# A change to a kernel

A Trainium2 kernel in raw Bass. Each change is traced through the code before it is run; then its result is given, and at the end why.

## The inputs

From the reference program:

~~~python
D_MODEL = 1024
BATCH = 1
SEQ = 512
DEPTH = 2
HG_HEADS = 4
HG_DK = 128
HG_DV = 128
HG_WIDTH = HG_HEADS * HG_DK
HG_CHUNK = 16
HG_F_MIN = 1e-6
S5_WIDTH = 512
S5_GROUP = 16
S5_GROUPS = S5_WIDTH // S5_GROUP
S5_STATE = 64
RET_HEADS = 4
RET_DK = 128
RET_DV = 128
RET_WIDTH = RET_HEADS * RET_DK
RET_CHUNK = 128
ROPE_BASE = 10000.0
N_BRANCH = 3
MIX_WIDTH = HG_WIDTH + S5_WIDTH + RET_WIDTH
IN_COLS = 4 * HG_WIDTH + S5_WIDTH + 4 * RET_WIDTH + N_BRANCH * D_MODEL
MEM_LEN = 256
XA_HEADS = 4
XA_DH = D_MODEL // XA_HEADS
PEER_HEADS = 8
PEER_NKEYS = 128
PEER_EXPERTS = PEER_NKEYS * PEER_NKEYS
PEER_DQ = 256
PEER_DH = PEER_DQ // 2
PEER_TOPK = 16
PEER_BLOCK = 128
EPS = 1e-6
F32 = jnp.float32
kernel_name = 'hybrid_hgrn2_s5_retnet_peer_block'
~~~

The reference program's inputs, by name, type and shape:

~~~text
x: float32 [1, 512, 1024]
mem: float32 [1, 256, 1024]
positions: int32 [1, 512]
norm_mix: float32 [2, 1024]
w_in: float32 [2, 1024, 7680]
b_gate: float32 [2, 3072]
hgrn_lb: float32 [2, 512]
hgrn_norm: float32 [2, 512]
s5_lambda_re: float32 [2, 32, 64]
s5_lambda_im: float32 [2, 32, 64]
s5_log_step: float32 [2, 32]
s5_b_re: float32 [2, 32, 64, 16]
s5_b_im: float32 [2, 32, 64, 16]
s5_c_re: float32 [2, 32, 16, 64]
s5_c_im: float32 [2, 32, 16, 64]
s5_d: float32 [2, 512]
s5_w_glu: float32 [2, 512, 512]
s5_b_glu: float32 [2, 512]
w_branch: float32 [2, 1536, 1024]
w_out: float32 [2, 1024, 1024]
norm_cross: float32 [2, 1024]
norm_mem: float32 [2, 1024]
xa_wq: float32 [2, 1024, 1024]
xa_wkv: float32 [2, 1024, 2048]
xa_wo: float32 [2, 1024, 1024]
norm_ffn: float32 [2, 1024]
peer_wq: float32 [2, 1024, 2048]
peer_keys: float32 [2, 8, 2, 128, 128]
peer_u: float32 [2, 16384, 1024]
peer_v: float32 [2, 16384, 1024]
norm_final: float32 [1024]
~~~

## The kernel

This version passes the check below. Parts that the changes do not touch are left out, as marked.

~~~python
import itertools
from contextlib import ExitStack, contextmanager
import numpy as np
import concourse.bass as bass
from concourse import mybir
P = 128
D = 1024
T = 512
L = 2
TB = T // P
KD = D // P
W = 512
H = 4
MEM = 256
MB = MEM // P
# ... lines 16 to 19 left out
SLOTS = PH * TOPK
# ... lines 21 to 34 left out
AX = mybir.AxisListType.X
# ... lines 36 to 49 left out
HC = H * TB
_serial = itertools.count()
_pool = []
def buffer(nc, name, shape, dtype):
    return nc.sbuf_tensor(f"{name}_{next(_serial)}", shape, dtype)
@contextmanager
def stage(nc, *names, weights=None):
    assert len(names) <= len(_pool)
    yield dict(zip(names, _pool))
    with nc.Block() as block:
# ... lines 60 to 67 stand in the diff
    for c in range(TB):
        row = h * TB + c
        mm = nc.tensor.matmul(bank, m.one_col[:, HC - 1 - row:2 * HC - 1 - row], x[:, c * P:(c + 1) * P], start=(row == 0), stop=(row == HC - 1))
    return mm
def spread_head(nc, m, bank, rows, h):
    for c in range(TB):
        row = h * TB + c
        mm = nc.tensor.matmul(bank[:, c * P:(c + 1) * P], m.ident[0:HC, row:row + 1].broadcast_to([HC, P]), rows, start=True, stop=True)
    return mm
class SsmTables:
# ... lines 78 to 105 left out
    def link(self, ins):
        self.then(ins)
        self.settle()
# ... lines 109 to 121 left out
class Weights:
    def __init__(self, m, raw, turn, n, src, depth=KD):
        self.raw, self.arrived, self.n, self.src = [x[:, 0:depth, :] for x in raw], m.weights_in[turn % 2], n, src
    def load(self, sp, t, p):
        sp.dma_start(self.raw[p].rearrange("p k n -> p (k n)"), self.src(t)).then_inc(self.arrived[p], 16)
# ... lines 127 to 131 left out
class Linear:
    def __init__(self, nc, ctx, s, kind, weights, act, nb, N, psum, norm=None):
        self.nc, self.s, self.kind, self.n, self.weights, self.norm = nc, s, kind, weights.n, weights, norm
        self.act, self.nb, self.N, self.ps = act, nb, N, psum
        self.raw, self.ready = weights.raw, weights.arrived
        self.hi = [ctx.enter_context(buffer(nc, f"w_hi{i}", [P, KD * P], F32R)) for i in range(2)]
        self.lo = [ctx.enter_context(buffer(nc, f"w_lo{i}", [P, KD * P], F32R)) for i in range(2)]
    def unit_of(self, p, q):
        return self.raw[p][:, :, q * P:(q + 1) * P] if self.kind == "fm" else self.raw[p][:, 2 * q:2 * q + 2, :]
    def shaped(self, x):
        return x[:].rearrange("p (k n) -> p k n", n=P if self.kind == "fm" else W)
    def arrivals(self, t, p, first):
        return 16 if first else (t - p) * 8 + 16
    def first_loads(self, sp):
        raw, src = self.raw[0], self.weights.src(0).rearrange("p (k n) -> p k n", n=W)
        sp.dma_start(raw[:, :, 0:P], src[:, :, 0:P]).then_inc(self.s["first_unit"], 16)
        sp.dma_start(raw[:, :, P:], src[:, :, P:]).then_inc(self.ready[0], 16)
        self.weights.load(sp, 1, 1)
    def sync(self, sp, following=None, behind=None):
        def load(t, p, first):
            if not first:
                sp.wait_ge(self.s["lo_done"], (t - 1) * 4)
                self.weights.load(sp, t, p)
            if behind is not None and t >= 2:
                behind(sp, t - 2)
# ... lines 157 to 169 left out
    def unit(self, pe, t, p, first, q):
# ... lines 171 to 173 left out
        w_hi, w_lo = self.shaped(self.hi[q % 2]), self.shaped(self.lo[q % 2])
        if self.kind == "fm":
# ... lines 176 to 178 left out
            for x, (w, a) in enumerate(three):
                for k in range(KD):
                    if self.norm is not None and (t, q, x) == (0, 0, 0):
                        pe.wait_ge(self.s["norm_lo"], KD + k + 1)
# ... lines 183 to 193 left out
        mm.then_inc(self.s["unit_mm"], 1)
    def high(self, a, t, p, first, q):
        if self.norm is not None and t == 0 and q < 2:
            a.wait_ge(self.s["first_unit"] if q == 0 else self.ready[0], 16)
        elif q == 0:
            a.wait_ge(self.ready[p], self.arrivals(t, p, first))
        if not (first and p == 0 and q < 2):
            a.wait_ge(self.s["unit_mm"], t * 4 + q - 1)
        a.copy(self.shaped(self.hi[q % 2]), self.unit_of(p, q)).then_inc(self.s["hi_done"], 1)
    def low(self, v, t, p, first, q):
        v.wait_ge(self.s["hi_done"], t * 4 + q + 1)
        v.tensor_tensor(self.shaped(self.lo[q % 2]), self.unit_of(p, q), self.shaped(self.hi[q % 2]).bitcast(F32),
                        ALU.subtract).then_inc(self.s["lo_done"], 1)
    def block_out(self, eng, t, p, b, copy):
        eng.wait_ge(self.s["unit_mm"], t * 4 + (b + 1 if self.kind == "fm" else 4))
        bank = b if self.kind == "fm" else 4 * p + b
        copy(t, b, self.ps[:, bank, 0:self.N]).then_inc(self.s["evac_done"], 1)
# ... lines 211 to 224 left out
    def scalar(self, a, copy=None, beside=None):
# ... lines 226 to 234 left out
    def vector(self, v, copy=None, beside=None):
# ... lines 236 to 271 left out
            def _(sp):
                for dst, src in loads:
                    sp.dma_start(dst, src).then_inc(s["loaded"], 16)
            @block.vector
            def _(v):
                st = Steps(v, s["dve_step"])
# ... lines 278 to 295 left out
            def _(a):
                a.wait_ge(s["angles_ready"], 1)
                a.activation(m.sin[:], red[:], ACT.Sin).then_inc(s["trig_ready"], 1)
                a.activation(m.cos[:], cred[:], ACT.Sin).then_inc(s["trig_ready"], 1)
                a.activation(lbs[:, 0, :], lbs[:, 0, :], ACT.Exp).then_inc(s["trig_ready"], 1)
                a.activation(lbs[:, 1, :], lbs[:, 1, :], ACT.Exp).then_inc(s["trig_ready"], 1)
class Norm:
    SEMS = ("sumsq", "sumsq_v", "mean_made", "root", "inverse", "scaled", "turned", "norm_hi", "norm_lo")
    HALF = 2 * P
    def __init__(self, nc, ctx, m, s, src, nblk, gains, dsts, psum):
        self.nc, self.m, self.s, self.src, self.nblk, self.psum = nc, m, s, src, nblk, psum
# ... lines 307 to 311 left out
    def squares(self, a):
        for b in range(0, self.nblk, 2):
            a.activation(self.xn[:, b, :], self.src[:, b, :], ACT.Square, accum_out=self.ss[:, b:b + 1]).then_inc(self.s["sumsq"], 1)
        a.activation(self.idle[:], self.m.ones[:, 0:1], ACT.Sqrt)
        a.wait_ge(self.s["mean_made"], 1)
        a.activation(self.rs[:, 0:self.nblk], self.ms[:, 0:self.nblk], ACT.Sqrt).then_inc(self.s["root"], 1)
    def scales(self, v):
        s, n = self.s, self.nblk
        for b in range(1, n, 2):
            v.scalar_tensor_tensor(self.xn[:, b, :], self.src[:, b, :], 1.0, self.src[:, b, :], ALU.mult, ALU.mult,
                                   accum_out=self.ss[:, b:b + 1]).then_inc(s["sumsq_v"], 1)
# ... lines 323 to 343 left out
    def highs(self, a):
        for i, (half, k, gain, (d_hi, d_lo)) in enumerate(self.outs):
            a.wait_ge(self.s["turned"], half * 4 + min(k, 3) + 1)
            if k >= 4:
                a.wait_ge(self.s["norm_lo"], i - i % self.each - 3 * self.each)
            a.activation(d_hi[:, k, self.columns(half)], self.place(half, k), ACT.Copy, scale=gain[:, k:k + 1]).then_inc(self.s["norm_hi"], 1)
    def lows(self, v):
        for i, (half, k, gain, (d_hi, d_lo)) in enumerate(self.outs):
            v.wait_ge(self.s["norm_hi"], i - i % self.each + self.each)
            v.scalar_tensor_tensor(d_lo[:, k, self.columns(half)], self.place(half, k), gain[:, k:k + 1], d_hi[:, k, self.columns(half)].bitcast(F32),
                                   ALU.mult, ALU.subtract).then_inc(self.s["norm_lo"], 1)
def norm_stage(nc, m, src, nblk, gains, dsts, psum, weights):
    with ExitStack() as ctx, stage(nc, *Norm.SEMS) as s:
        norm = Norm(nc, ctx, m, s, src, nblk, gains, dsts, psum)
        with nc.Block() as block:
            @block.sync
            def _(sp):
                weights.start(sp)
            @block.scalar
            def _(a):
                norm.squares(a)
                norm.highs(a)
            @block.vector
            def _(v):
                norm.scales(v)
                norm.lows(v)
            block.tensor(norm.turns)
def normed_stage(nc, m, gain, weights, act, psum, copy, following=None, ahead=None):
    with ExitStack() as ctx, stage(nc, *LINEAR_SEMS, *Norm.SEMS, "first_unit", weights=weights) as s:
        norm = Norm(nc, ctx, m, s, m.X, TB, [gain], [act], psum)
# ... lines 374 to 376 left out
            def _(sp):
                lin.first_loads(sp)
                if ahead is not None:
                    ahead(sp)
                lin.sync(sp, following)
            @block.tensor
            def _(pe):
                norm.turns(pe)
                lin.tensor(pe)
            @block.scalar
            def _(a):
                norm.squares(a)
                lin.high(a, 0, 0, True, 0)
                norm.highs(a)
                lin.scalar(a, copy)
            @block.vector
            def _(v):
                norm.scales(v)
                lin.low(v, 0, 0, True, 0)
                norm.lows(v)
                lin.vector(v)
def linear_stage(nc, kind, weights, act, nb, N, psum, copy, on="scalar", following=None):
# ... lines 399 to 410 left out
        sb = lambda n, sh, dt=F32: ctx.enter_context(buffer(nc, n, sh, dt))
# ... lines 412 to 423 left out
            def _(sp):
                sp.dma_start(masks[:], io["c_masks"]).then_inc(s["masks_in"], 16)
# ... lines 426 to 460 left out
                st = Steps(v, s["dve_step"])
# ... lines 462 to 553 left out
        sb = lambda n, sh, dt=F32: ctx.enter_context(buffer(nc, n, sh, dt))
# ... lines 555 to 562 left out
            def _(sp):
                sp.dma_start(dmat[:], io["c_dmat"]).then_inc(s["dmat_in"], 16)
                for n, (part, rest) in enumerate(tabs.parts(m.tables_dram[l])):
                    sp.dma_start(part, rest).then_inc(s["tables_in"], 16)
                sp.wait_ge(s["tables_in"], 16 * (n + 1))
# ... lines 568 to 579 left out
                        nc.tensor.matmul(psum[:, n % 4, 0:T - c * P], k[:, h, c * P:(c + 1) * P], q[:, h, c * P:], start=True, stop=True).then_inc(s["score_mm"], 1)
# ... lines 581 to 612 left out
            def _(pool):
                pool.memset(tabs.pc[:, :, 0:J5 - 1, :], 0.0).then_inc(s["zeros"], 1)
                for n, (x, h) in enumerate(rows):
                    pool.wait_ge(s["swapped"], n + 1)
                    pool.tensor_tensor(x[:, h, :], x[:, h, :], m.cos[:], ALU.mult).then_inc(s["times_cos"], 1)
            @block.vector
            def _(v):
                st = Steps(v, s["dve_step"])
# ... lines 621 to 656 left out
    SEMS = ("bc_in", "table_step", "dt_in", "exp_in", "exp_done", "sin_in", "sin_done", "tab_in", "tab_done", "table_made", "table_out")
    def __init__(self, m, io, l, tabs, bc, scratch, s, sb):
        self.m, self.io, self.l, self.tabs, self.bc, self.scratch, self.s = m, io, l, tabs, bc, scratch, s
        self.sm = m.small[:, l, :]
        self.nvec = sb("nvec", [P, N5])
        self.t = sb("t5", [P, 18 + J5, G5])
        self.pr, self.pi = sb("pr", [P, J5 + 1, G5]), sb("pi", [P, J5 + 1, G5])
# ... lines 664 to 669 left out
    def load(self, sp):
        sp.dma_start(self.bc[:].rearrange("p a g c -> p (a g c)"), tile_at(self.io["s5_bc"], self.l)).then_inc(self.s["bc_in"], 16)
        sp.dma_start(self.nvec[:], self.io["c_nvec"]).then_inc(self.s["bc_in"], 16)
# ... lines 673 to 695 left out
        a.activation(self.r8, self.u1, ACT.Exp, scale=float(J5)).then_inc(self.s["exp_done"], 1)
    def turns(self, a):
        a.wait_ge(self.s["sin_in"], 1)
        a.activation(self.aim, self.red, ACT.Sin).then_inc(self.s["sin_done"], 1)
        a.activation(self.are, self.cred, ACT.Sin).then_inc(self.s["sin_done"], 1)
# ... lines 701 to 720 left out
        st = self.st = Steps(v, s["table_step"])
# ... lines 722 to 739 left out
        s, tabs, bc, st = self.s, self.tabs, self.bc, self.st
# ... lines 741 to 855 left out
def ssm_stage(nc, m, sm, tabs, u, work, spare, rows, w_glu, psum):
    with ExitStack() as ctx, stage(nc, "dve_step", "rows_mm", "sorted_even", "sorted_odd", "turn_mm", "turn_copied", "w_mm", "w_copied",
# ... lines 858 to 860 left out
        sb = lambda n, sh, dt=F32: ctx.enter_context(buffer(nc, n, sh, dt))
        PER = 8
        NB = G5 // PER
        HALF = J5 // 2
# ... lines 865 to 954 left out
                def out(b):
                    pe.wait_ge(s["yt_copied"], 2 * b + 2)
                    if b >= 2:
                        pe.wait_ge(s["out_copied"], b - 1)
                    for j in range(J5):
                        mm = nc.tensor.transpose(psum[:, 6 + b % 2, j * N5:(j + 1) * N5], y64[:, j, b * P:(b + 1) * P], m.ident[0:N5, 0:N5])
                    mm.then_inc(s["out_mm"], 1)
# ... lines 962 to 1000 left out
                st = Steps(v, s["dve_step"])
# ... lines 1002 to 1034 left out
def glu_stage(nc, m, w, y, out, sm, psum, weights, gates):
    with stage(nc, "mm_done", "sig_done", "out_done") as s:
        c0 = COL["b_glu"][0]
        with nc.Block() as block:
            @block.sync
            def _(sp):
                weights.start(sp)
                for br in range(3):
                    sp.dma_start(gates[:, br * KD:(br + 1) * KD, :].rearrange("p (t b) n -> p t (b n)", t=2),
                                 m.rest_dram[2 * br:2 * br + 2].rearrange("t p n -> p t n")).then_inc(m.gates_in[br], 16)
            @block.tensor
            def _(pe):
                for b in range(4):
                    for k in range(4):
                        mm = nc.tensor.matmul(psum[:, b, :], w[:, k, b * P:(b + 1) * P], y[:, k, :], start=(k == 0), stop=(k == 3))
                    mm.then_inc(s["mm_done"], 1)
            @block.scalar
            def _(a):
                for b in range(4):
                    a.wait_ge(s["mm_done"], b + 1)
                    a.activation(out[:, b, :], psum[:, b, :], ACT.Sigmoid, bias=sm[:, c0 + b:c0 + b + 1]).then_inc(s["sig_done"], 1)
            @block.vector
            def _(v):
                for b in range(4):
                    v.wait_ge(s["sig_done"], b + 1)
                    v.tensor_tensor(out[:, b, :], out[:, b, :], y[:, b, :], ALU.mult).then_inc(s["out_done"], 1)
# ... lines 1061 to 1068 left out
        def copy(t, b, bank):
            if t >= 2 and b == 0:
                nc.scalar.wait_ge(rested[t % 2], 16 * (t // 2))
            return nc.scalar.activation(held[t % 2][:, b, :], bank, ACT.Sigmoid, bias=sm[:, c0 + t * 4 + b:c0 + t * 4 + b + 1])
# ... lines 1073 to 1077 left out
            def _(sp):
                lin.sync(sp, None, rest_tile)
                for p in range(2):
                    sp.wait_ge(rested[p], 16 * (weights.n // 2))
            block.tensor(lin.tensor)
            @block.scalar
            def _(a):
                def logs(n):
                    if n == 6:
                        a.wait_ge(s["f_ready"], 1)
                        a.activation(f2(z), f2(z), ACT.Ln).then_inc(s["log_done"], 1)
                lin.scalar(a, copy, logs)
            @block.vector
            def _(v):
                st = Steps(v, s["dve_step"])
# ... lines 1093 to 1112 left out
def hi_lo(nc, name, shape):
    with buffer(nc, name + "_hi", shape, F32R) as hi, buffer(nc, name + "_lo", shape, F32R) as lo:
        yield hi, lo
def merge_stage(nc, m, l, weights, branches, gates, parts, following, psum):
    NBR, HALF = 3, 4
    with ExitStack() as ctx, stage(nc, "branch_hi", "branch_lo", "w_hi", "w_lo", "unit_mm", "weighed", "added",
                                   "sum_hi", "sum_lo", weights=weights) as s:
        hi = [ctx.enter_context(buffer(nc, f"wm_hi{i}", [P, 4, P], F32R)) for i in range(2)]
        lo = [ctx.enter_context(buffer(nc, f"wm_lo{i}", [P, 4, P], F32R)) for i in range(2)]
        raw, ready = weights.raw, weights.arrived
# ... lines 1123 to 1125 left out
        unit_of = lambda n: raw[n // HALF % 2][:, :, (n % HALF) * P:(n % HALF + 1) * P]
        early = {0: 0, 6: 1, 12: 2}
        with nc.Block() as block:
            @block.sync
            def _(sp):
                for t in range(2, weights.n + 2):
                    sp.wait_ge(s["w_lo"], HALF * (t - 1))
                    if t < weights.n:
                        weights.load(sp, t, t % 2)
                    else:
                        following.load(sp, t - weights.n, t % 2)
            @block.tensor
            def _(pe):
                for n in range(NU):
                    br = n // KD
                    pe.wait_ge(s["w_lo"], n + 1)
# ... lines 1142 to 1145 left out
                    w_hi, w_lo = hi[n % 2], lo[n % 2]
# ... lines 1147 to 1150 left out
                    mm.then_inc(s["unit_mm"], 1)
            @block.scalar
            def _(a):
                def sum_high(d):
                    a.wait_ge(s["added"], KD * (NBR - 2) + d + 1)
                    if d >= HALF:
                        a.wait_ge(s["unit_mm"], NU)
                    a.copy(p_hi[:, d, :], gates[:, d, :]).then_inc(s["sum_hi"], 1)
                for n in range(NU):
                    if n in early:
                        br = early[n]
                        if br == 2:
                            a.wait_ge(s["unit_mm"], KD)
# ... lines 1164 to 1167 left out
                    if n >= 2:
                        a.wait_ge(s["unit_mm"], n - 1)
                    a.copy(hi[n % 2][:], unit_of(n)).then_inc(s["w_hi"], 1)
# ... lines 1171 to 1175 left out
            def _(v):
                def weigh(n):
                    d = n % KD
                    v.wait_ge(s["unit_mm"], n + 1)
# ... lines 1180 to 1188 left out
                def sum_low(d):
                    v.wait_ge(s["sum_hi"], d + 1)
                    v.tensor_tensor(p_lo[:, d, :], gates[:, d, :], p_hi[:, d, :].bitcast(F32), ALU.subtract).then_inc(s["sum_lo"], 1)
                for n in range(NU):
                    if n in early:
                        br = early[n]
                        v.wait_ge(s["branch_hi"], br + 1)
                        v.tensor_tensor(operand(p_lo, br), branches[br], operand(p_hi, br).bitcast(F32), ALU.subtract).then_inc(s["branch_lo"], 1)
                    v.wait_ge(s["w_hi"], n + 1)
                    v.tensor_tensor(lo[n % 2][:], unit_of(n), hi[n % 2][:].bitcast(F32), ALU.subtract).then_inc(s["w_lo"], 1)
                    if n:
                        weigh(n - 1)
                    if 0 <= n - 19 < HALF:
                        sum_low(n - 19)
# ... lines 1203 to 1291 stand in the diff
    for n, (values, index, src, rest) in zip(first, rows):
        st.reach(n)
        st.then(v.max_index(index[:, 0:8], values[:, 0:8], src))
        replaced.append(st.then(v.match_replace(rest, values[:, 0:8], src, -3.0e38)))
    for n, (values, index, src, rest) in zip(replaced, rows):
        st.reach(n)
        second.append(st.then(v.max(values[:, 8:16], rest)))
    for n, (values, index, src, rest) in zip(second, rows):
        st.reach(n)
        st.then(v.max_index(index[:, 8:16], values[:, 8:16], rest))
NT = 2 * PH // 4
def keys_stage(nc, m, io, l, gain, weights, h, val, idx, sc, rest, u, psum):
    with ExitStack() as ctx, stage(nc, *LINEAR_SEMS, *Norm.SEMS, "first_unit", "keys_in", "score_mm", "score_copied", "chosen", "dve_step", weights=weights) as s:
        sb = lambda n, sh, dt=F32: ctx.enter_context(buffer(nc, n, sh, dt))
        keys = sb("keys", [P, 2 * PH, PK])
        qT = sb("qT", [P, 2, 4, T])
        norm = Norm(nc, ctx, m, s, m.X, TB, [gain], [h], psum)
        lin = Linear(nc, ctx, s, "fm", weights, h, 4, T, psum, norm)
        units = [(t, q) for t in range(NT) for q in range(4)]
        with nc.Block() as block:
            @block.sync
            def _(sp):
                lin.first_loads(sp)
                sp.dma_start(keys[:].rearrange("p a k -> p (a k)"), tile_at(io["keys"], l)).then_inc(s["keys_in"], 16)
                lin.sync(sp)
                for n in range(len(u)):
                    sp.dma_start(u[n][:], tile_at(io["peer_u"], l * PK + n)).then_inc(m.u_in[n], 16)
            @block.tensor
            def _(pe):
                def scores(t):
                    for tb in range(TB):
                        if t:
                            pe.wait_ge(s["score_copied"], TB * (t - 1) + tb + 1)
                        for x in range(4):
                            mm = nc.tensor.matmul(psum[:, 4 + tb, x * PK:(x + 1) * PK], qT[:, t % 2, x, tb * P:(tb + 1) * P], keys[:, 4 * t + x, :], start=True, stop=True)
                        mm.then_inc(s["score_mm"], 1)
                norm.turns(pe)
                for t, q in units:
                    lin.unit(pe, t, t % 2, t < 2, q)
                    if t and q == 0:
# ... lines 1332 to 1334 left out
                        scores(t - 1)
                pe.wait_ge(s["evac_done"], 4 * NT)
                scores(NT - 1)
            @block.scalar
            def _(a):
                def query(t, b, bank):
                    if t >= 2:
                        a.wait_ge(s["score_mm"], TB * (t - 1))
                    return a.copy(qT[:, t % 2, b, :], bank)
                def score(t, tb):
                    a.wait_ge(s["score_mm"], TB * t + tb + 1)
# ... lines 1346 to 1364 left out
                st = Steps(v, s["dve_step"])
# ... lines 1366 to 1380 left out
def experts_stage(nc, m, io, l, h_hi, h_lo, val, idx, sc, few, u, below, picks, gates_dram, dots_dram, psum):
    BT, Q, BANK = 16, 2, 4
# ... lines 1383 to 1392 left out
    with ExitStack() as ctx, stage(nc, "u_hi", "u_lo", "dot_mm", "gelu_done", "dots_out0", "dots_out1",
# ... lines 1394 to 1398 left out
        sb = lambda n, sh, dt=F32: ctx.enter_context(buffer(nc, n, sh, dt))
# ... lines 1400 to 1403 left out
        with ExitStack() as early:
# ... lines 1405 to 1413 left out
            with ExitStack() as choosing:
# ... lines 1415 to 1422 left out
                rc = tmp("rc", [P, 2, SLOTS], F16)
# ... lines 1424 to 1465 left out
        with nc.Block() as block:
# ... lines 1467 to 1598 left out
                def exps(tb):
                    a.wait_ge(s["best_in"], tb + 1)
                    a.activation(best[tb % 2][:], best[tb % 2][:], ACT.Exp).then_inc(s["exp_done"], 1)
# ... lines 1602 to 1650 left out
            def _(v):
                st = Steps(v, s["dve_step"])
# ... lines 1653 to 1753 left out
                def weigh(q):
                    v.wait_ge(s["hot_i"], q + 1)
                    for x in range(2):
                        v.tensor_tensor(part[q % 2][:, x], hot_i[:], row(q, 2 + x), ALU.mult).then_inc(s["weighed"], 1)
# ... lines 1758 to 1808 left out
                if work is not None:
                    first, second, owed = work.angles(v), work.powers_and_phases(v), 0
# ... lines 1811 to 1823 left out
                v.tensor_tensor(m.X[:, 0, :], m.X[:, 0, :], acc[:], ALU.add).then_inc(s["x_added"], 1)
# ... lines 1825 to 1828 left out
                        v.tensor_tensor(x, sum_bank(b, half), x, ALU.add).then_inc(s["x_added"], 1)
def final_stage(nc, m, io):
    with ExitStack() as ctx, stage(nc, "gain_in", "sumsq", "dve_step", "root", "ready", "stored") as s:
        gain = ctx.enter_context(buffer(nc, "gain", [P, D], F32))
# ... lines 1833 to 1836 left out
            def _(sp):
                sp.dma_start(gain[:], io["norm_final"].partition_broadcast(P)).then_inc(s["gain_in"], 16)
                for b in range(TB):
                    sp.wait_ge(s["ready"], b + 1)
                    sp.dma_start(io["out"][b * P:(b + 1) * P, :], m.X[:, b, :]).then_inc(s["stored"], 16)
                sp.wait_ge(s["stored"], 16 * TB)
            @block.scalar
            def _(a):
                for b in range(TB):
                    if b:
                        a.wait_ge(s["sumsq"], b)
                    a.activation(junk[:], m.X[:, b, :], ACT.Square, accum_out=ss[:, 0, b:b + 1]).then_inc(s["sumsq"], 1)
                a.wait_ge(s["dve_step"], 1)
                a.activation(ss[:, 1, :], ss[:, 0, :], ACT.Sqrt).then_inc(s["root"], 1)
            @block.vector
            def _(v):
                st = Steps(v, s["dve_step"])
# ... lines 1854 to 1860 left out
def copy_to(a, dst):
    def copy(t, b, bank):
        n = bank.shape[-1]
        return a.copy(dst[:, bass.ds(t * 4 + b, 1), 0:n].rearrange("p a n -> p (a n)"), bank)
    return copy
def mixer_layer(nc, m, io, l, sm, psum):
    a = nc.scalar
    part = lambda t, i: t[:, 4 * i:4 * i + 4, :]
    with buffer(nc, "fm", [P, 28, T], F32) as fm:
        with buffer(nc, "tm", [P, 2 * TB, W], F32) as tm:
          with buffer(nc, "kk", [P, H, T], F32) as kk:
# ... lines 1872 to 1879 left out
            with hi_lo(nc, "hT", [P, KD, T]) as h, ExitStack() as ctx:
                raw = two_tiles(nc, ctx)
# ... lines 1882 to 1893 left out
        with buffer(nc, "gates", [P, 3 * KD, T], F32) as gates, ExitStack() as ctx:
            raw = two_tiles(nc, ctx)
# ... lines 1896 to 1901 left out
def residual_stage(nc, m, weights, act, psum):
    v = nc.vector
    def add(t, b, bank):
        x = m.X[:, b, t * W:(t + 1) * W]
        return v.tensor_tensor(x, bank, x, ALU.add)
    linear_stage(nc, "tm", weights, act, TB, W, psum, add, on="vector")
def memory_stage(nc, m, io, weights, acts, psum):
    kinds = [kind for l in range(L) for kind in ("fm", "fm", "tm", "tm")]
    behind = list(itertools.accumulate([0] + [4 if kind == "fm" else MB for kind in kinds]))
    with ExitStack() as ctx, stage(nc, "hi_done", "lo_done", "unit_mm", "copied", "rested0", "rested1", *TableWork.SEMS, weights=weights) as s:
        sb = lambda n, sh, dt=F32: ctx.enter_context(buffer(nc, n, sh, dt))
        hi = [sb(f"w_hi{i}", [P, KD * P], F32R) for i in range(2)]
        lo = [sb(f"w_lo{i}", [P, KD * P], F32R) for i in range(2)]
# ... lines 1915 to 1920 left out
        raw, ready = weights.raw, weights.arrived
        units = [(t, q) for t in range(len(kinds)) for q in range(4)]
        unit_of = lambda t, q: raw[t % 2][:, :, q * P:(q + 1) * P] if kinds[t] == "fm" else raw[t % 2][:, 2 * q:2 * q + 2, :]
        shaped = lambda x, t: x[:].rearrange("p (k n) -> p k n", n=P if kinds[t] == "fm" else W)
        bank = lambda t, b: psum[:, 4 * (t % 2) + b, 0:MEM if kinds[t] == "fm" else W]
        with nc.Block() as block:
            @block.sync
            def _(sp):
                work.load(sp)
                for t in range(2, len(kinds) + 2):
# ... lines 1931 to 1936 left out
                    if kinds[r] == "fm":
                        sp.dma_start(rest[:, r % 2 * 4 * MEM:(r % 2 + 1) * 4 * MEM], made[r % 2][:]).then_inc(rested[r % 2], 16)
                    else:
                        sp.dma_start(rest[:, KD * MEM:].rearrange("p (b n) -> p b n", b=MB)[:, :, r % 2 * W:(r % 2 + 1) * W],
                                     made[r % 2][:].rearrange("p (b n) -> p b n", b=MB)).then_inc(rested[r % 2], 16)
# ... lines 1942 to 1947 left out
            def _(pe):
                for n, (t, q) in enumerate(units):
# ... lines 1950 to 1954 left out
                    w_hi, w_lo = shaped(hi[n % 2], t), shaped(lo[n % 2], t)
# ... lines 1956 to 1959 left out
                    else:
                        for b in range(MB):
                            for x, (w, a) in enumerate([(w_lo, a_hi), (w_hi, a_lo), (w_hi, a_hi)]):
                                for k in range(2):
                                    mm = nc.tensor.matmul(bank(t, b), a[:, 2 * q + k, b * P:(b + 1) * P], w[:, k, :],
                                                          start=(q == 0 and x == 0 and k == 0), stop=(q == 3 and x == 2 and k == 1))
                    mm.then_inc(s["unit_mm"], 1)
            @block.scalar
            def _(a):
                def copy_out(n):
# ... lines 1970 to 1972 left out
                    if kinds[t] == "fm":
                        a.wait_ge(s["unit_mm"], n + 1)
                        a.copy(made[t % 2][:, q * MEM:(q + 1) * MEM], bank(t, q)).then_inc(s["copied"], 1)
                    elif q == 3:
                        a.wait_ge(s["unit_mm"], n + 1)
                        for b in range(MB):
                            a.copy(made[t % 2][:, b * W:(b + 1) * W], bank(t, b)).then_inc(s["copied"], 1)
                work.step_size(a)
                for n, (t, q) in enumerate(units):
                    if q == 0:
                        a.wait_ge(ready[t % 2], 16 * (t // 2 + 1))
                    if n >= 2:
                        a.wait_ge(s["unit_mm"], n - 1)
                    a.copy(shaped(hi[n % 2], t), unit_of(t, q)).then_inc(s["hi_done"], 1)
# ... lines 1987 to 1990 left out
                    elif n == 2:
                        work.turns(a)
                    elif n == 26:
# ... lines 1994 to 1997 left out
            def _(v):
                first, second, owed = work.angles(v), work.powers_and_phases(v), 0
                for n, (t, q) in enumerate(units):
                    v.wait_ge(s["hi_done"], n + 1)
                    v.tensor_tensor(shaped(lo[n % 2], t), unit_of(t, q), shaped(hi[n % 2], t).bitcast(F32), ALU.subtract).then_inc(s["lo_done"], 1)
                    if n < 2:
                        advance(first, 16 * SMALL)
                    elif n >= 4:
                        owed = advance(second, PACE, owed)
                advance(second, 1000)
                work.last(v)
def memory_layers(nc, m, io, psum):
    c = COL["norm_mem"][0]
    tiles = [(io[name], 2 * l + t) for l in range(L) for name in ("xa_k", "xa_v") for t in range(2)]
    with ExitStack() as ctx:
        raw = two_tiles(nc, ctx)
        weights = Weights(m, raw, 0, len(tiles), lambda t: tile_at(*tiles[t]))
        acts = [ctx.enter_context(hi_lo(nc, f"memT{l}", [P, KD, MEM])) for l in range(L)]
        with buffer(nc, "mem", [P, MB, D], F32) as mem:
            setup_stage(nc, io, m, mem)
# ... lines 2018 to 2024 stand in the diff
        v_tm = sb("v_tm", [P, MB, D])
        qT = sb("qT", [P, KD, T])
        raw = two_tiles(nc, ctx)
        w_q, w_o = (Weights(m, raw, i + 1, 2, lambda t, name=name: tile_at(io[name], l * 2 + t))
                    for i, name in enumerate(("xa_q", "xa_o")))
        def load_memory(sp):
            rest = m.memory_dram[l]
# ... lines 2032 to 2042 stand in the diff
        picks = [base.enter_context(buffer(nc, n, [P, *sh], dt)) for n, sh, dt in
                 (("pick", [2, SLOTS], U32), ("pick_w", [SLOTS], F32), ("pick_d", [SLOTS], F32), ("token", [1], F32))]
        h = below.enter_context(hi_lo(nc, "h", [P, KD, T]))
        u = [below.enter_context(buffer(nc, f"u{i}", [P, D], F32)) for i in range(RING)]
        val = below.enter_context(buffer(nc, "val", [P, TB, 2 * PH, TOPK], F32))
        idx = below.enter_context(buffer(nc, "idx", [P, TB, 2 * PH, TOPK], U32))
        sc = below.enter_context(buffer(nc, "sc", [P, TB, 4, PK], F32))
        few = below.enter_context(buffer(nc, "few", [P, 4, PK], F32))
        with ExitStack() as ctx:
            w_query = Weights(m, two_tiles(nc, ctx), 1, 4, lambda t: tile_at(io["peer_wq"], l * 4 + t))
            keys_stage(nc, m, io, l, sm[:, c:c + KD], w_query, h, val, idx, sc, few, u, psum)
        experts_stage(nc, m, io, l, h[0], h[1], val, idx, sc, few, u, below, picks, m.gates_dram, m.dots_dram, psum)
def trunk(nc, io):
    m = Resident()
    m.X = nc.alloc_sbuf_tensor("X", [P, TB, D], F32)
    m.ident = nc.alloc_sbuf_tensor("ident", [P, P], F32)
# ... lines 2059 to 2065 left out
    m.small = nc.alloc_sbuf_tensor("small", [P, L, NSMALL], F32)
    psum = nc.alloc_psum_tensor("psum", [P, 8, 512], F32)
    _pool[:] = [nc.alloc_semaphore(f"stage_sem{i}") for i in range(75)]
    m.rows_picked = [nc.alloc_semaphore(f"rows_picked{i}") for i in range(3)]
    m.memory_in = nc.alloc_semaphore("memory_in")
    m.memory_dram = nc.dram_tensor("keys_and_values_of_memory", (L, P, KD * MEM + MB * D), F32, kind="Internal").ap()
# ... lines 2072 to 2079 left out
    for l in range(L):
        sm = m.small[:, l, :]
        mixer_layer(nc, m, io, l, sm, psum)
        cross_layer(nc, m, io, l, sm, psum)
        expert_layer(nc, m, io, l, sm, psum)
# ... lines 2085 to 2111 left out
    both = lambda v: np.concatenate([v, v], 1)
# ... lines 2113 to 2153 left out
~~~

## The check

Each version is built for the chip and then run in the instruction-level simulator with its race detector on. The run must end, and the outputs must be finite and agree with the reference within bounds. A version can fail by a data race, a semaphore race, a deadlock, NaN or inf, wrong values, a read of memory that it has not written, or a refusal by the build. The simulator fills memory that was never written with NaN and refuses most reads of bytes that still belong to an earlier tile.

## Change 1, to the kernel above

~~~diff
--- before.py
+++ after.py
@@ -60,8 +60,8 @@
         @block.sync
         def _(sp):
             sp.sem_clear(range(_pool[0].num, _pool[len(names) - 1].num + 1))
-            if weights is not None:
-                sp.sem_clear(range(weights.arrived[0].num, weights.arrived[1].num + 1))
+            for x in weights if isinstance(weights, tuple) else (weights,) if weights is not None else ():
+                sp.sem_clear(range(x.arrived[0].num, x.arrived[1].num + 1))
 class Resident:
     pass
 def sums_of_head(nc, m, bank, x, h):
@@ -1203,89 +1203,209 @@
                 weigh(NU - 1)
                 for d in range(HALF, KD):
                     sum_low(d)
-def attend_stage(nc, m, l, q, k, v_tm, out, psum):
-    XH, XD = 4, 2
+def cross_stage(nc, m, l, gain, w_q, w_o, h, o_parts, qT, kT, v_tm, load_memory, psum):
+    XH, XD, NQ = 4, 2, KD
     scale = float(XD * P) ** -0.5
-    with ExitStack() as ctx, stage(nc, "score_mm", "neg_done", "exp_done", "dve_step", "p_ready", "turned", "pt_copied", "o_mm", "o_hi", "o_lo") as s:
+    with ExitStack() as ctx, stage(nc, *Norm.SEMS, "first_unit", "w_hi", "w_lo", "unit_mm", "query_copied", "score_mm", "neg_done", "exp_done", "dve_step",
+                                   "p_ready", "turned", "pt_copied", "o_mm", "o_hi", "o_lo", "x_added", weights=(w_q, w_o)) as s:
         sb = lambda n, sh, dt=F32: ctx.enter_context(buffer(nc, n, sh, dt))
-        out_hi, out_lo = out
+        norm = Norm(nc, ctx, m, s, m.X, TB, [gain], [h], psum)
+        hi = [sb(f"w_hi{i}", [P, KD * P], F32R) for i in range(2)]
+        lo = [sb(f"w_lo{i}", [P, KD * P], F32R) for i in range(2)]
         pr = [sb(f"prob{i}", [P, TB, MEM]) for i in range(2)]
         pt = [sb(f"probT{i}", [P, MB, T]) for i in range(2)]
         mx, sm_, rc = sb("mx", [P, XH, TB]), sb("sme", [P, XH, TB]), sb("rc", [P, XH, TB])
+        (h_hi, h_lo), (o_hi, o_lo) = h, o_parts
+        raw = w_q.raw
+        unit_of = lambda n: raw[n // 4 % 2][:, :, n % 4 * P:(n % 4 + 1) * P] if n < NQ else raw[n // 4 % 2][:, 2 * (n % 4):2 * (n % 4) + 2, :]
+        shaped = lambda x, n: x[:].rearrange("p (k n) -> p k n", n=P if n < NQ else W)
+        query_bank = lambda n: psum[:, n % 2, :]
+        score_bank = lambda b: psum[:, 2 + b // 2, (b % 2) * MEM:(b % 2 + 1) * MEM]
+        head_bank = lambda i: psum[:, 4 + i, :]
+        out_bank = lambda t, b: psum[:, ((6, 7, 0, 1), (2, 3, 4, 5))[t][b], :]
         with nc.Block() as block:
+            @block.sync
+            def _(sp):
+                first, src = raw[0], w_q.src(0).rearrange("p (k n) -> p k n", n=W)
+                sp.dma_start(first[:, :, 0:P], src[:, :, 0:P]).then_inc(s["first_unit"], 16)
+                sp.dma_start(first[:, :, P:], src[:, :, P:]).then_inc(w_q.arrived[0], 16)
+                w_q.load(sp, 1, 1)
+                load_memory(sp)
+                for t in range(2):
+                    sp.wait_ge(s["w_lo"], 4 * t + 4)
+                    w_o.load(sp, t, t)
             @block.tensor
             def _(pe):
-                pe.wait_ge(m.memory_in, 32 * (l + 1))
-                def scores(h):
-                    if h >= 2:
-                        pe.wait_ge(s["exp_done"], TB * (h - 1))
+                matmul = nc.tensor.matmul
+                def query(n):
+                    pe.wait_ge(s["w_lo"], n + 1)
+                    if n >= 2:
+                        pe.wait_ge(s["query_copied"], n - 1)
+                    w_hi, w_lo = shaped(hi[n % 2], n), shaped(lo[n % 2], n)
+                    for x, (w, a) in enumerate([(w_hi, h_lo), (w_lo, h_hi), (w_hi, h_hi)]):
+                        for k in range(KD):
+                            if (n, x) == (0, 0):
+                                pe.wait_ge(s["norm_lo"], KD + k + 1)
+                            mm = matmul(query_bank(n), w[:, k, :], a[:, k, :], start=(x == 0 and k == 0), stop=(x == 2 and k == KD - 1))
+                    mm.then_inc(s["unit_mm"], 1)
+                def scores(i):
+                    if i == 0:
+                        pe.wait_ge(m.memory_in, 32 * (l + 1))
+                    pe.wait_ge(s["query_copied"], XD * (i + 1))
+                    if i:
+                        pe.wait_ge(s["exp_done"], TB * i)
                     for b in range(TB):
-                        for kk in range(XD):
-                            mm = nc.tensor.matmul(psum[:, 2 * (h % 2) + b // 2, (b % 2) * MEM:(b % 2 + 1) * MEM],
-                                                  q[:, XD * h + kk, b * P:(b + 1) * P], k[:, XD * h + kk, 0:MEM], start=(kk == 0), stop=(kk == XD - 1))
+                        for k in range(XD):
+                            mm = matmul(score_bank(b), qT[:, XD * i + k, b * P:(b + 1) * P], kT[:, XD * i + k, 0:MEM], start=(k == 0), stop=(k == XD - 1))
                     mm.then_inc(s["score_mm"], 1)
-                scores(0)
-                for h in range(XH):
-                    if h + 1 < XH:
-                        scores(h + 1)
-                    pe.wait_ge(s["p_ready"], h + 1)
-                    if h >= 1:
-                        pe.wait_ge(s["pt_copied"], MB * h)
+                def turn(i):
+                    pe.wait_ge(s["p_ready"], i + 1)
+                    if i:
+                        pe.wait_ge(s["o_lo"], XD * i)
                     for j in range(MB):
                         for b in range(TB):
-                            mm = nc.tensor.transpose(psum[:, 4 + j, b * P:(b + 1) * P], pr[h % 2][:, b, j * P:(j + 1) * P], m.ident[:])
+                            mm = nc.tensor.transpose(head_bank(j)[:, b * P:(b + 1) * P], pr[i % 2][:, b, j * P:(j + 1) * P], m.ident[:])
                         mm.then_inc(s["turned"], 1)
-                    pe.wait_ge(s["pt_copied"], MB * (h + 1))
+                def values(i):
+                    pe.wait_ge(s["pt_copied"], MB * (i + 1))
                     for e in range(XD):
-                        if h >= 1:
-                            pe.wait_ge(s["o_lo"], XD * (h - 1) + e + 1)
                         for j in range(MB):
-                            mm = nc.tensor.matmul(psum[:, 6 + e, :], v_tm[:, j, (XD * h + e) * P:(XD * h + e + 1) * P], pt[h % 2][:, j, :],
-                                                  start=(j == 0), stop=(j == MB - 1))
+                            mm = matmul(head_bank(e), v_tm[:, j, (XD * i + e) * P:(XD * i + e + 1) * P], pt[i % 2][:, j, :], start=(j == 0), stop=(j == MB - 1))
                         mm.then_inc(s["o_mm"], 1)
+                def out(t, q):
+                    n = NQ + 4 * t + q
+                    pe.wait_ge(s["w_lo"], n + 1)
+                    if t == 0:
+                        pe.wait_ge(s["o_lo"], XD * (q + 1))
+                    if (t, q) == (0, 0):
+                        pe.wait_ge(s["query_copied"], NQ)
+                    w_hi, w_lo = shaped(hi[n % 2], n), shaped(lo[n % 2], n)
+                    for b in range(TB):
+                        for x, (w, a) in enumerate([(w_lo, o_hi), (w_hi, o_lo), (w_hi, o_hi)]):
+                            for k in range(2):
+                                mm = matmul(out_bank(t, b), a[:, 2 * q + k, b * P:(b + 1) * P], w[:, k, :],
+                                            start=(q == 0 and x == 0 and k == 0), stop=(q == 3 and x == 2 and k == 1))
+                    mm.then_inc(s["unit_mm"], 1)
+                norm.turns(pe)
+                query(0)
+                query(1)
+                for i in range(XH):
+                    if i < XH - 1:
+                        query(2 * i + 2)
+                    else:
+                        out(0, 0)
+                    scores(i)
+                    if i:
+                        values(i - 1)
+                    if i < XH - 1:
+                        query(2 * i + 3)
+                    else:
+                        out(0, 1)
+                    turn(i)
+                out(0, 2)
+                values(XH - 1)
+                out(0, 3)
+                for q in range(4):
+                    out(1, q)
+            @block.scalar
+            def _(a):
+                def high(n):
+                    if n == 0:
+                        a.wait_ge(s["first_unit"], 16)
+                    elif n == 1:
+                        a.wait_ge(w_q.arrived[0], 16)
+                    elif n % 4 == 0:
+                        a.wait_ge((w_q if n < NQ else w_o).arrived[n // 4 % 2], 16)
+                    if n >= 2:
+                        a.wait_ge(s["unit_mm"], n - 1)
+                    a.copy(shaped(hi[n % 2], n), unit_of(n)).then_inc(s["w_hi"], 1)
+                def query_out(n):
+                    a.wait_ge(s["unit_mm"], n + 1)
+                    a.copy(qT[:, n, :], query_bank(n)).then_inc(s["query_copied"], 1)
+                def exps(i):
+                    a.wait_ge(s["neg_done"], i + 1)
+                    if i >= 2:
+                        a.wait_ge(s["turned"], MB * (i - 1))
+                    for b in range(TB):
+                        a.activation(pr[i % 2][:, b, :], score_bank(b), ACT.Exp,
+                                     bias=mx[:, i, b:b + 1], scale=scale, accum_out=sm_[:, i, b:b + 1]).then_inc(s["exp_done"], 1)
+                def turned_out(i):
+                    for j in range(MB):
+                        a.wait_ge(s["turned"], MB * i + j + 1)
+                        if i >= 2:
+                            a.wait_ge(s["o_mm"], XD * (i - 1))
+                        a.copy(pt[i % 2][:, j, :], head_bank(j)).then_inc(s["pt_copied"], 1)
+                def values_out(i):
+                    for e in range(XD):
+                        a.wait_ge(s["o_mm"], XD * i + e + 1)
+                        a.copy(o_hi[:, XD * i + e, :], head_bank(e)).then_inc(s["o_hi"], 1)
+                norm.squares(a)
+                high(0)
+                norm.highs(a)
+                high(1)
+                for n in range(2):
+                    high(n + 2)
+                    query_out(n)
+                for i in range(XH):
+                    high(2 * i + 4)
+                    if i < XH - 1:
+                        query_out(2 * i + 2)
+                    exps(i)
+                    if i:
+                        values_out(i - 1)
+                    high(2 * i + 5)
+                    if i < XH - 1:
+                        query_out(2 * i + 3)
+                    turned_out(i)
+                high(12)
+                values_out(XH - 1)
+                for n in range(13, 16):
+                    high(n)
             @block.vector
             def _(v):
                 st = Steps(v, s["dve_step"])
-                def largest(h):
-                    v.wait_ge(s["score_mm"], h + 1)
-                    bank = psum[:, 2 * (h % 2):2 * (h % 2) + 2, :].rearrange("p a (b n) -> p (a b) n", n=MEM)
-                    st.link(v.tensor_reduce(mx[:, h, :], bank, AX, ALU.max))
-                    v.tensor_scalar(mx[:, h, :], mx[:, h, :], -scale, None, ALU.mult).then_inc(s["neg_done"], 1)
-                def low(h):
-                    for o in range(XD * h, XD * h + XD):
+                def low(n):
+                    v.wait_ge(s["w_hi"], n + 1)
+                    v.tensor_tensor(shaped(lo[n % 2], n), unit_of(n), shaped(hi[n % 2], n).bitcast(F32), ALU.subtract).then_inc(s["w_lo"], 1)
+                def largest(i):
+                    v.wait_ge(s["score_mm"], i + 1)
+                    st.link(v.tensor_reduce(mx[:, i, :], psum[:, 2:4, :].rearrange("p a (b n) -> p (a b) n", n=MEM), AX, ALU.max))
+                    v.tensor_scalar(mx[:, i, :], mx[:, i, :], -scale, None, ALU.mult).then_inc(s["neg_done"], 1)
+                def weigh(i):
+                    v.wait_ge(s["exp_done"], TB * (i + 1))
+                    st.link(v.reciprocal(rc[:, i, :], sm_[:, i, :]))
+                    v.tensor_tensor(pr[i % 2][:], pr[i % 2][:], rc[:, i, :].rearrange("p (b n) -> p b n", n=1).broadcast_to([P, TB, MEM]), ALU.mult).then_inc(s["p_ready"], 1)
+                def values_low(i):
+                    for o in range(XD * i, XD * i + XD):
                         v.wait_ge(s["o_hi"], o + 1)
-                        v.tensor_tensor(out_lo[:, o, :], psum[:, 6 + o % XD, :], out_hi[:, o, :].bitcast(F32), ALU.subtract).then_inc(s["o_lo"], 1)
-                largest(0)
-                for h in range(XH):
-                    if h + 1 < XH:
-                        largest(h + 1)
-                    v.wait_ge(s["exp_done"], TB * (h + 1))
-                    st.link(v.reciprocal(rc[:, h, :], sm_[:, h, :]))
-                    v.tensor_tensor(pr[h % 2][:], pr[h % 2][:], rc[:, h, :].rearrange("p (b n) -> p b n", n=1).broadcast_to([P, TB, MEM]), ALU.mult).then_inc(s["p_ready"], 1)
-                    if h:
-                        low(h - 1)
-                low(XH - 1)
-            @block.scalar
-            def _(a):
-                def exps(h):
-                    a.wait_ge(s["neg_done"], h + 1)
-                    if h >= 2:
-                        a.wait_ge(s["turned"], MB * (h - 1))
-                    for b in range(TB):
-                        a.activation(pr[h % 2][:, b, :], psum[:, 2 * (h % 2) + b // 2, (b % 2) * MEM:(b % 2 + 1) * MEM], ACT.Exp,
-                                     bias=mx[:, h, b:b + 1], scale=scale, accum_out=sm_[:, h, b:b + 1]).then_inc(s["exp_done"], 1)
-                exps(0)
-                for h in range(XH):
-                    if h + 1 < XH:
-                        exps(h + 1)
-                    for j in range(MB):
-                        a.wait_ge(s["turned"], MB * h + j + 1)
-                        if h >= 2:
-                            a.wait_ge(s["o_mm"], XD * (h - 1))
-                        a.copy(pt[h % 2][:, j, :], psum[:, 4 + j, :]).then_inc(s["pt_copied"], 1)
-                    for e in range(XD):
-                        a.wait_ge(s["o_mm"], XD * h + e + 1)
-                        a.copy(out_hi[:, XD * h + e, :], psum[:, 6 + e, :]).then_inc(s["o_hi"], 1)
+                        v.tensor_tensor(o_lo[:, o, :], head_bank(o % XD), o_hi[:, o, :].bitcast(F32), ALU.subtract).then_inc(s["o_lo"], 1)
+                def add(t, b):
+                    x = m.X[:, b, t * W:(t + 1) * W]
+                    v.wait_ge(s["unit_mm"], NQ + 4 * t + 4)
+                    v.tensor_tensor(x, out_bank(t, b), x, ALU.add).then_inc(s["x_added"], 1)
+                norm.scales(v)
+                low(0)
+                norm.lows(v)
+                for n in range(1, 4):
+                    low(n)
+                for i in range(XH):
+                    low(2 * i + 4)
+                    largest(i)
+                    weigh(i)
+                    if i:
+                        values_low(i - 1)
+                    low(2 * i + 5)
+                low(12)
+                values_low(XH - 1)
+                low(13)
+                add(0, 0)
+                add(0, 1)
+                low(14)
+                add(0, 2)
+                add(0, 3)
+                low(15)
+                for b in range(TB):
+                    add(1, b)
 def top16(v, st, rows):
     first = [st.then(v.max(values[:, 0:8], src)) for values, index, src, rest in rows]
     replaced, second = [], []
@@ -2018,7 +2138,6 @@
             norm_stage(nc, m, mem, MB, [m.small[:, l, c:c + KD] for l in range(L)], acts, psum, weights)
         memory_stage(nc, m, io, weights, acts, psum)
 def cross_layer(nc, m, io, l, sm, psum):
-    a = nc.scalar
     with ExitStack() as ctx:
         sb = lambda n, sh, dt=F32: ctx.enter_context(buffer(nc, n, sh, dt))
         kT = sb("kT", [P, KD, MEM])
@@ -2032,11 +2151,8 @@
             sp.dma_start(kT[:].rearrange("p k n -> p (k n)"), rest[:, 0:KD * MEM]).then_inc(m.memory_in, 16)
             sp.dma_start(v_tm[:].rearrange("p b n -> p (b n)"), rest[:, KD * MEM:]).then_inc(m.memory_in, 16)
         c = COL["norm_cross"][0]
-        with hi_lo(nc, "hT", [P, KD, T]) as h:
-            normed_stage(nc, m, sm[:, c:c + KD], w_q, h, psum, copy_to(a, qT), w_o, load_memory)
-        with hi_lo(nc, "oT", [P, KD, T]) as o_parts:
-            attend_stage(nc, m, l, qT, kT, v_tm, o_parts, psum)
-            residual_stage(nc, m, w_o, o_parts, psum)
+        with hi_lo(nc, "hT", [P, KD, T]) as h, hi_lo(nc, "oT", [P, KD, T]) as o_parts:
+            cross_stage(nc, m, l, sm[:, c:c + KD], w_q, w_o, h, o_parts, qT, kT, v_tm, load_memory, psum)
 def expert_layer(nc, m, io, l, sm, psum):
     c = COL["norm_ffn"][0]
     with ExitStack() as base, ExitStack() as below:
~~~

### Trace

1. Hunks in order.
 - `stage`: the closing `sem_clear` accepts a tuple of Weights.
 - `attend_stage` is replaced by `cross_stage`, which fuses norm, query projection, attention and output projection. It touches banks 0-7, `w_hi/w_lo/unit_mm/query_copied/...`, buffers `hi, lo, pr, pt, mx, sm_, rc`, and `m.X`.
 - `cross_layer` loses `a`, holds `hT` and `oT` together, and calls `cross_stage` once.

2. Stage bookkeeping. Norm has 9 names and 16 more follow, so 25 against a pool of 75. In `stage` the `yield` stands before the Block with `sem_clear`, so the clear runs after the body. `w_q` has turn 1 and `w_o` turn 2 % 2 = 0, hence different `arrived` pairs. Every load into them is waited on before the stage ends: `w_q.arrived[0]` at n=1, `[1]` at n=4, `w_o.arrived[0]` at n=8, `[1]` at n=12, each to 16. Each pair gets one DMA per semaphore (the first 128 columns go to `first_unit`). No in-flight increment meets the clear.

3. Space. Does holding `hT` and `oT` together fit? Per partition: kT 8 KiB, v_tm 8, qT 16, raw 32, hT 32, oT 32, w hi/lo 16, xn about 16, pr 8, pt 8: 176 KiB, then X 16, giving 192 plus residents. Visible residents are small (`ident` is 0.5 KiB). The mixer opens fm 56, tm 16, kk 8, hT 32, raw 32, and a normed linear stage there would add 16 + 16, also 176. Some resident lines are left out, so the total cannot be formed; against roughly 208 KiB usable in the Trainium skill's SBUF page, about 16 KiB remains for the rest. No overflow is shown.

4. Raw tiles. Can `w_o` overwrite a tile in use? SP waits `w_lo` >= 4 before filling raw[0] and >= 8 before raw[1]. `low(3)` is the last reader of raw[0], after `w_hi` >= 4, and `low(7)` the last of raw[1]. `unit_of` for n=8..11 gives raw[0] rows 2q:2q+2, and n=12..15 gives raw[1]. This matches `shaped` at n >= 8, 2 x 512 in 1024 elements.

5. hi/lo rings. `high(n)` waits `unit_mm` >= n-1, meaning unit n-2 has finished. `low(n)` waits `w_hi` >= n+1 and so inherits that. `unit_mm` rises in unit order: PE issues query 0..7, then out 8..15.

6. Norm against `query(0)`. The waits on `norm_lo` from 9 to 16 precede each k of the first product. Where `place` puts its halves is left out; bank 0 is also what `Linear` wrote under the same wait, and `highs` waits for the low of k-4 because those two share a bank, which fits four banks per half. Half 0 is fully read at `norm_lo` = 8. From `query(1)` on all 16 are done.

7. Query banks 0,1. `query(n)` waits `query_copied` >= n-1, so unit n-2 was copied. `scores(i)` waits `query_copied` >= 2(i+1), covering qT rows 2i and 2i+1. `memory_in` >= 32(l+1) needs both loads of this layer, and kT and v_tm are read only afterwards.

8. Score banks 2,3. `scores(1)` waits `exp_done` >= 4, and those reads follow `neg_done`, which follows the reduce. Two groups share one bank, but the second group's start comes after the first has finished; the skill's PSUM page says a start clears bits and not data, so the first group's values stay.

9. Banks 4,5. `turn(i)` waits `o_lo` >= 2i, at i=1 >= 2: both `values_low(0)` reads are done, each after its ACT read. `values(i)` waits `pt_copied` >= 2(i+1). While DVE reads bank 4 for e=0, ACT reads bank 5 for e=1. Can ACT return to bank 4 early? Its next use is `turned_out(i+1)`, behind the turn that waited for `o_lo`. No collision remains.

10. pr and pt rings. `exps(2)` waits `turned` >= 2, so turn(0) has read pr[0], itself behind `p_ready`. `turned_out(2)` waits `o_mm` >= 2, so values(0) has read pt[0]. At i=3 the numbers are 4 and 4, for turn(1) and values(1). On DVE, `st.link` separates the reduce from the scaling and the reciprocal from the multiply.

11. Output banks. out(0,*) uses 6,7,0,1; the first waits `query_copied` >= 8, freeing 0 and 1. No other unit writes them between q=0 and q=3, so the accumulation survives scores(3), values and turn(3). out(1,*) uses 2,3,4,5, after out(0,3) waited `o_lo` >= 8; that lies behind values(3), turn(3), `p_ready` 4 and `exp_done` 16. Input rows: out(0,q) waits `o_lo` >= 2(q+1), exactly rows 2q and 2q+1. Adds of t=0 read 6,7,0,1 while PE writes 2-5; adds of t=1 wait `unit_mm` >= 16.

12. Deadlock walk.
 - Start: `high(2)` needs `unit_mm` 1; query(0) needs `w_lo` 1 and norm. Then `high(3)` needs unit 2 and `low(3)` follows.
 - i=0: `high(4)` needs unit_mm 3 from query(2), which needs `w_lo` 3 and `query_copied` 1, both supplied. exps(0) follows scores(0), weigh(0), then `high(5)` with unit_mm 4 from query(3), then turn(0).
 - i=1: `high(6)` needs unit_mm 5 from query(4), placed after turn(0), whose `p_ready` 1 is out. scores(1), exps(1), values(0), values_out(0), values_low(0), query(5), turn(1) with `o_lo` 2: satisfied.
 - i=2: `high(8)` needs w_o.arrived[0], loaded at `w_lo` 4. turn(2) needs `o_lo` 4 from values_low(1), which precedes `low(9)` on DVE.

13. The end of the walk. i=3: `high(10)` needs unit_mm 9 from out(0,0), which needs `w_lo` 9, given by `low(8)` in i=2. scores(3), exps(3), weigh(3), values(2), values_out(2), values_low(2). out(0,1) needs `w_lo` 10 and `o_lo` 4; `high(11)` needs unit_mm 10. turn(3) needs `o_lo` 6. `high(12)` needs unit_mm 11 from out(0,2) with `w_lo` 11 and `o_lo` 6. `low(12)`, values(3), values_out(3), values_low(3), out(0,3) gives 12, `high(13)`, `low(13)`, add(0,0). `high(14)` needs 13 from out(1,0) with `w_lo` 13; `high(15)` needs 14 with `w_lo` 14. Nothing blocks.

14. Arithmetic and names. Query omits only lo*lo, as the other three-product lines do, and the `start/stop` flags bracket 24 products. out opens at q=0,x=0,k=0 and closes at q=3,x=2,k=1. The bias is minus scale times the maximum, over 4 x 256 columns matching `score_bank`. F32R copies and subtractions keep the former operand kinds; no GpSimd or DMA operand is in PSUM. `m.X` is added to after all norm reads.

15. Weighing. No fault was met. The riskiest access is out(1,0) writing banks 4,5 and 2,3, closed by `pe.wait_ge(s["o_lo"], XD * (q + 1))` at q=3. Residual doubt lies in the unseen residents' space and Norm's unseen bank placement. The forecast is that the version will pass.

Verdict before the run: it passes the check (chance of passing: 87 in 100).

### Result

The version failed with a data race.

~~~text
PsumBankConflict: PSUM bank conflict (core 0): Activation READ(psum) and the earlier PE WRITE(psum) both use PSUM bank 4, partitions 0-31, and nothing orders them: the earlier instruction is PE instruction #3340 and engine Activation is only synchronized with PE instructions through #3336.
Prior Instruction I-6377 :  PE Matmult out=[dt.float32@psum_set+2432:[[4096, 128], [1, 128]]] in=[dt.float32@ident_set:[[128, 128], [1, 128]], dt.float32@prob0_127_set+768:[[1024, 128], [1, 128]]] start_tensor_calc=True stop_tensor_calc=True is_transpose=True tile_size=(128, 128) tile_position=(0, 0)  update:S[stage_sem19]++1
Current Instruction I-6845 : ACT TensorCopy wait:S[stage_sem19]>=1 out=[dt.float32@probT0_129_set:[[1024, 128], [1, 512]]] in=[dt.float32@psum_set+2048:[[4096, 128], [1, 512]]]  update:S[stage_sem20]++1
~~~

## Trying a fix

The message pairs the fourth transpose into `head_bank(0)`, PE #3340 of `turn(0)`, with the first copy of `turned_out(0)`, which waits `stage_sem19` >= 1. That wait orders nothing, because its count was already met. `cross_stage` lists `*Norm.SEMS`, which contains "turned", and then lists "turned" again. `dict(zip(names, _pool))` keeps the later entry, counting from 0 index 19, so Norm's turns increment it too. `highs` waits for `half * 4 + min(k, 3) + 1`, so it has reached 8 before `turn(0)`. ACT's ordering against PE then ends likely at `query(3)`, #3336, by `unit_mm` >= 4. The added names line set this off; the waits in `exps` are equally void. The repair chosen here is separate counts. A distinct name at all four attention uses gives that; offsets of 8 would keep the counts coupled. No other printed name list repeats a name.

~~~diff
--- before.py
+++ after.py
@@ -1208,5 +1208,5 @@
     scale = float(XD * P) ** -0.5
     with ExitStack() as ctx, stage(nc, *Norm.SEMS, "first_unit", "w_hi", "w_lo", "unit_mm", "query_copied", "score_mm", "neg_done", "exp_done", "dve_step",
-                                   "p_ready", "turned", "pt_copied", "o_mm", "o_hi", "o_lo", "x_added", weights=(w_q, w_o)) as s:
+                                   "p_ready", "prob_turned", "pt_copied", "o_mm", "o_hi", "o_lo", "x_added", weights=(w_q, w_o)) as s:
         sb = lambda n, sh, dt=F32: ctx.enter_context(buffer(nc, n, sh, dt))
         norm = Norm(nc, ctx, m, s, m.X, TB, [gain], [h], psum)
@@ -1266,5 +1266,5 @@
                         for b in range(TB):
                             mm = nc.tensor.transpose(head_bank(j)[:, b * P:(b + 1) * P], pr[i % 2][:, b, j * P:(j + 1) * P], m.ident[:])
-                        mm.then_inc(s["turned"], 1)
+                        mm.then_inc(s["prob_turned"], 1)
                 def values(i):
                     pe.wait_ge(s["pt_copied"], MB * (i + 1))
@@ -1326,5 +1326,5 @@
                     a.wait_ge(s["neg_done"], i + 1)
                     if i >= 2:
-                        a.wait_ge(s["turned"], MB * (i - 1))
+                        a.wait_ge(s["prob_turned"], MB * (i - 1))
                     for b in range(TB):
                         a.activation(pr[i % 2][:, b, :], score_bank(b), ACT.Exp,
@@ -1332,5 +1332,5 @@
                 def turned_out(i):
                     for j in range(MB):
-                        a.wait_ge(s["turned"], MB * i + j + 1)
+                        a.wait_ge(s["prob_turned"], MB * i + j + 1)
                         if i >= 2:
                             a.wait_ge(s["o_mm"], XD * (i - 1))
~~~

Norm now counts on index 6 and attention on index 19, which starts at 0, so the first copy waits for #3340 and the `pr` ring waits count real turns. The list still has 25 names within 75 and the same clear range, and no buffer is added. Waits that formerly passed at once now block, but `turn(i)` needs nothing that comes later on ACT or DVE. A fault hidden behind the early stop remains possible, though the bank and ring waits recount cleanly. Chance of passing: 91 in 100.

The patched version passed the check.

The run confirms the cause: with the attention turns counted under "prob_turned", the reported conflict is gone and no further fault appears. It was not run on a chip. The patch cures the fault and adds no order beyond what the waits were written to give; the fusion stays whole, and no overlap that the program could safely use is given up. No other printed line needs the same mend. `LINEAR_SEMS` and parts of some other name lists are left out, so they could not be compared. Most of Norm's body is left out too; that its turns raise "turned" is read off the waits in `highs`.

## Why change 1 failed

A wait on a count orders only the increments that make up that count; an increment from another phase can meet it early. The rule follows from the code's `wait_ge` and `then_inc` lines. Before the change, `attend_stage` named its semaphores without `Norm.SEMS`. A chip can be harmed: the Trainium skill's PSUM page has a colliding write and read raise `PSUM_COLLISION`. Without overlap, ACT could copy stale bank contents.

The trace in hindsight. Step 2 counted the pool, "Norm has 9 names and 16 more follow", and never compared the names. The 25 entries make only 24 distinct keys.

Step 10 held that "`exps(2)` waits `turned` >= 2, so turn(0) has read pr[0]", and that at i=3 a count of 4 stands for turn(1). Neither follows while the norm's increments meet both counts. The `pr` ring itself was still ordered another way: `exps(i)` also waits `neg_done` >= i + 1, which follows scores(i), and PE issues scores(i) after turn(i-2). Step 9 put `turned_out(i+1)` "behind the turn that waited for `o_lo`", which rests on the same count, and never tested PE's write against ACT's read there. Its "No collision remains" is false, and step 15's "No fault was met" falls with it.

The walk of steps 12 and 13 never names `turned`. The patched version makes those waits block, and it ran to its end.

To carry over. When a change fuses stages whose semaphores are looked up by name, compare every name in the joined lists for repeats, and for a shared one add up, before trusting a wait value, all increments that are ordered neither after the wait nor after the increments it is meant to count.
